# Rescheduling the operand-sum jobs on the GPSIMD queue between the mixer blocks and the up-projection cycles

A Trainium2 kernel in raw Bass, reviewed for correctness before it was run.

## The reference

~~~python
import jax, jax.numpy as jnp
from jax import lax
import numpy as np
D_MODEL = 1024
BATCH = 1
SEQ = 2048
DEPTH = 1
N_MIXERS = 4
EPS = 1e-6
D_FF = 4 * D_MODEL
A_CHUNK = 128
A_GROUPS = 8
A_WIDTH = D_MODEL
A_GDIM = A_WIDTH // A_GROUPS
B_WIDTH = D_MODEL
B_KSIZE = 3
C_WINDOWS = (2, 4, 8, 16)
C_GROUPS = len(C_WINDOWS)
C_GDIM = D_MODEL // C_GROUPS
D_HEADS = 16
D_LAT = 128
D_VDIM = D_MODEL // D_HEADS
D_IDX_HEADS = 8
D_IDX_DIM = 64
D_TOPK_MAX = 256
D_QBLOCK = 128
D_SPLITS = (D_HEADS * D_LAT,
            D_HEADS * D_LAT + D_LAT,
            D_HEADS * D_LAT + D_LAT + D_IDX_HEADS * D_IDX_DIM,
            D_HEADS * D_LAT + D_LAT + D_IDX_HEADS * D_IDX_DIM + D_IDX_DIM)
D_IN_COLS = D_SPLITS[-1] + D_IDX_HEADS
kernel_name = "hybrid_interleaved_sgu_conv_pool_dsa"
def _type_counts():
    return [sum(1 for i in range(DEPTH) if i % N_MIXERS == m) for m in range(N_MIXERS)]
def rmsnorm(x, g):
    xf = x.astype(jnp.float32)
    y = xf * lax.rsqrt(jnp.mean(xf * xf, axis=-1, keepdims=True) + EPS)
    return (y * g.astype(jnp.float32)).astype(x.dtype)
def mixer_chunked_sgu(h, w_in, v_g, w_s, b_s, w_out):
    bsz, L, _ = h.shape
    z = jax.nn.gelu(h @ w_in)
    u, v = jnp.split(z, 2, axis=-1)
    v = rmsnorm(v, v_g)
    n = L // A_CHUNK
    v = v.reshape(bsz, n, A_CHUNK, A_GROUPS, A_GDIM)
    causal = jnp.tril(jnp.ones((A_CHUNK, A_CHUNK), dtype=bool))
    ws = jnp.where(causal[None], w_s, jnp.zeros_like(w_s)).astype(v.dtype)
    s = jnp.einsum('gts,bnsgc->bntgc', ws, v) + b_s.T.astype(v.dtype)[None, None, :, :, None]
    s = s.reshape(bsz, L, A_WIDTH)
    return (u * s) @ w_out
def mixer_short_conv(h, w_in, conv_w, w_out):
    bg, cg, hv = jnp.split(h @ w_in, 3, axis=-1)
    z = cg * hv
    y = lax.conv_general_dilated(z, conv_w.astype(z.dtype), window_strides=(1,),
                                 padding=[(B_KSIZE - 1, 0)],
                                 dimension_numbers=('NWC', 'WIO', 'NWC'),
                                 feature_group_count=B_WIDTH)
    return (bg * y) @ w_out
def mixer_multiscale_pool(h, w_in, w_grp, scale):
    bsz, L, _ = h.shape
    z = h @ w_in
    zf = z.astype(jnp.float32).reshape(bsz, L, C_GROUPS, C_GDIM)
    cs = jnp.cumsum(zf, axis=1)
    cs = jnp.concatenate([jnp.zeros_like(cs[:, :1]), cs], axis=1)
    t = jnp.arange(L)
    pooled = []
    for g, w in enumerate(C_WINDOWS):
        lo = jnp.maximum(t + 1 - w, 0)
        seg = cs[:, 1:, g] - cs[:, lo, g]
        cnt = (t + 1 - lo).astype(jnp.float32)
        pooled.append(seg / cnt[None, :, None])
    pooled = jnp.stack(pooled, axis=2) - zf
    y = jnp.einsum('blgc,gcd->blgd', pooled.astype(z.dtype), w_grp)
    return y.reshape(bsz, L, D_MODEL) * scale
def mixer_dsa(h, w_in, kv_g, w_uv, w_out):
    bsz, L, _ = h.shape
    topk = min(D_TOPK_MAX, L // 4)
    q, c, qi, ki, wi = jnp.split(h @ w_in, list(D_SPLITS), axis=-1)
    q = q.reshape(bsz, L, D_HEADS, D_LAT)
    c = rmsnorm(c, kv_g)
    qi = qi.reshape(bsz, L, D_IDX_HEADS, D_IDX_DIM)
    wi = wi * (D_IDX_HEADS ** -0.5 * D_IDX_DIM ** -0.5)
    n_blk = L // D_QBLOCK
    key_pos = jnp.arange(L)
    def to_blocks(a):
        return a.reshape(bsz, n_blk, D_QBLOCK, *a.shape[2:]).swapaxes(0, 1)
    def block(args):
        qb, qib, wib, blk = args
        qpos = blk * D_QBLOCK + jnp.arange(D_QBLOCK)
        logits = jnp.einsum('bthd,bsd->bths', qib, ki)
        score = jnp.einsum('bths,bth->bts', jax.nn.relu(logits).astype(jnp.float32),
                           wib.astype(jnp.float32))
        causal = key_pos[None, :] <= qpos[:, None]
        score = jnp.where(causal[None], score, -jnp.inf)
        _, idx = lax.top_k(score, topk)
        kv_sel = jax.vmap(lambda cb, ib: cb[ib])(c, idx)
        valid = idx <= qpos[None, :, None]
        att = jnp.einsum('bthd,btkd->bthk', qb, kv_sel).astype(jnp.float32) * (D_LAT ** -0.5)
        att = jnp.where(valid[:, :, None, :], att, -jnp.inf)
        p = jax.nn.softmax(att, axis=-1).astype(c.dtype)
        return jnp.einsum('bthk,btkd->bthd', p, kv_sel)
    o = lax.map(block, (to_blocks(q), to_blocks(qi), to_blocks(wi), jnp.arange(n_blk)))
    o = o.swapaxes(0, 1).reshape(bsz, L, D_HEADS, D_LAT)
    o = jnp.einsum('blhc,hcv->blhv', o, w_uv).reshape(bsz, L, D_HEADS * D_VDIM)
    return o @ w_out
def channel_mlp(h, w1, w2):
    a = jax.nn.relu(h @ w1)
    return (a * a) @ w2
def setup_inputs(seed: int = 0) -> dict:
    key = jax.random.key(seed)
    ks = iter(jax.random.split(key, 32))
    nA, nB, nC, nD = _type_counts()
    f32 = jnp.float32
    def nrm(shape, scale):
        return jax.random.normal(next(ks), shape, f32) * scale
    def gain(shape):
        return 1.0 + 0.02 * jax.random.normal(next(ks), shape, f32)
    return {
        "x": jax.random.normal(next(ks), (BATCH, SEQ, D_MODEL), f32),
        "norm_mix_g": gain((DEPTH, D_MODEL)),
        "norm_mlp_g": gain((DEPTH, D_MODEL)),
        "final_g": gain((D_MODEL,)),
        "a_w_in": nrm((nA, D_MODEL, 2 * A_WIDTH), D_MODEL ** -0.5),
        "a_v_g": gain((nA, A_WIDTH)),
        "a_w_s": nrm((nA, A_GROUPS, A_CHUNK, A_CHUNK), A_CHUNK ** -0.5),
        "a_b_s": gain((nA, A_GROUPS, A_CHUNK)),
        "a_w_out": nrm((nA, A_WIDTH, D_MODEL), A_WIDTH ** -0.5),
        "b_w_in": nrm((nB, D_MODEL, 3 * B_WIDTH), D_MODEL ** -0.5),
        "b_conv_w": nrm((nB, B_KSIZE, 1, B_WIDTH), B_KSIZE ** -0.5),
        "b_w_out": nrm((nB, B_WIDTH, D_MODEL), B_WIDTH ** -0.5),
        "c_w_in": nrm((nC, D_MODEL, D_MODEL), D_MODEL ** -0.5),
        "c_w_grp": nrm((nC, C_GROUPS, C_GDIM, C_GDIM), C_GDIM ** -0.5),
        "c_scale": gain((nC, D_MODEL)),
        "d_w_in": nrm((nD, D_MODEL, D_IN_COLS), D_MODEL ** -0.5),
        "d_kv_g": gain((nD, D_LAT)),
        "d_w_uv": nrm((nD, D_HEADS, D_LAT, D_VDIM), D_LAT ** -0.5),
        "d_w_out": nrm((nD, D_HEADS * D_VDIM, D_MODEL), (D_HEADS * D_VDIM) ** -0.5),
        "mlp_w1": nrm((DEPTH, D_MODEL, D_FF), D_MODEL ** -0.5),
        "mlp_w2": nrm((DEPTH, D_FF, D_MODEL), D_FF ** -0.5),
    }
def reference(x, norm_mix_g, norm_mlp_g, final_g, a_w_in, a_v_g, a_w_s, a_b_s, a_w_out,
              b_w_in, b_conv_w, b_w_out, c_w_in, c_w_grp, c_scale,
              d_w_in, d_kv_g, d_w_uv, d_w_out, mlp_w1, mlp_w2):
    for i in range(DEPTH):
        m, j = i % N_MIXERS, i // N_MIXERS
        h = rmsnorm(x, norm_mix_g[i])
        if m == 0:
            y = mixer_chunked_sgu(h, a_w_in[j], a_v_g[j], a_w_s[j], a_b_s[j], a_w_out[j])
        elif m == 1:
            y = mixer_short_conv(h, b_w_in[j], b_conv_w[j], b_w_out[j])
        elif m == 2:
            y = mixer_multiscale_pool(h, c_w_in[j], c_w_grp[j], c_scale[j])
        else:
            y = mixer_dsa(h, d_w_in[j], d_kv_g[j], d_w_uv[j], d_w_out[j])
        x = x + y
        x = x + channel_mlp(rmsnorm(x, norm_mlp_g[i]), mlp_w1[i], mlp_w2[i])
    return rmsnorm(x, final_g)
_drawn_inputs = setup_inputs
def setup_inputs(seed=0):
    import zlib
    import numpy as np
    out = dict(_drawn_inputs(seed))
    spreads = {}
    factors = {'norm_mix_g': 3.306,
     'norm_mlp_g': 12.53,
     'final_g': 9.009,
     'a_v_g': 26.976,
     'a_b_s': 18.958}
    for name, (base, spread) in spreads.items():
        noise = np.random.default_rng([zlib.crc32(name.encode()), seed]).standard_normal(out[name].shape)
        drawn = base * np.exp(spread * noise) if base else spread * noise
        out[name] = __import__('jax').numpy.asarray(drawn.astype(out[name].dtype))
    for name, factor in factors.items():
        out[name] = (out[name] * factor).astype(out[name].dtype)
    return out
~~~

## The kernel before

This version passed the check below.

Parts that the change does not touch are left out, as marked.

~~~python
from contextlib import ExitStack
import concourse.bass as bass
from concourse import mybir
ALU = mybir.AluOpType
ACT = mybir.ActivationFunctionType
F32 = mybir.dt.float32
F32R = mybir.dt.float32r
BF16 = mybir.dt.bfloat16
P = 128
N = 512
EPS = 1e-6
SLOTS = 4
HI, LO = 0, 1
PASSES = ((HI, HI), (HI, LO), (LO, HI))
STEPS = 7
A11, A12, A21, A22, S2, S4, S3, S1 = range(8)
ACT_OPERAND = (A11, A12, S2, S1, S3, S4, A22)
B11, B12, B21, B22, T2, T1, T4, T3 = range(8)
WT_OPERAND = (B11, B21, T2, T1, T3, B22, T4)
def build(nc: bass.Bass, x, norm_mix_g, norm_mlp_g, final_g, a_w_in, a_v_g, a_w_s, a_b_s, a_w_out,
          mlp_w1, mlp_w2, out):
    _, L, D = x.shape
    F = mlp_w1.shape[2]
    G = a_w_s.shape[1]
    KD = D // P
    TT = N // P
    KU = 4
    BLOCKS = L // N
    PAIRS = BLOCKS // 2
    CHUNKS = F // (2 * N)
    assert D == 2 * N and G == KD == 8 and a_w_s.shape[2] == P and KU * P == N
    assert L == 4 * N and F == 4 * D
    UV, UU, UO, UNITS = 0, 4, 8, 12
    FIRST = BLOCKS * UNITS
    UP = PAIRS * CHUNKS
    CYCLES = 2 * UP
    LAST = CYCLES * STEPS
# ... lines 38 to 43 left out
    wsum = nc.dram_tensor("wsum", [2 * CHUNKS, P, 4, KU * N], F32, kind="Internal").ap()
    xs = nc.dram_tensor("xs", [PAIRS, P, 8, KU * N], F32, kind="Internal").ap()
    a2s = nc.dram_tensor("a2s", [UP, P, STEPS, KU * N], F32, kind="Internal").ap()
    x1s = nc.dram_tensor("x1s", [BLOCKS, P, TT, D], F32, kind="Internal").ap()
    ROW = 4 * D
    HALF = KD * N * 4
# ... lines 50 to 56 left out
    UNIT = KU * N * 4
    ring = region(2 * SLOTS * UNIT)
    AB = [region(2 * HALF) for _ in range(2)]
# ... lines 60 to 88 left out
    Y = [sb("Y0", [P, 2 * TT, D], F32, C1), sb("Y1", [P, 2 * TT, D], F32, X1)]
# ... lines 90 to 106 left out
    with ExitStack() as ctx:
        BANK = [[ctx.enter_context(nc.psum_tensor(f"bank{s}{j}", [P, N], F32)) for j in range(4)]
                for s in range(2)]
        def sem(name):
            return ctx.enter_context(nc.semaphore(name))
# ... lines 112 to 125 left out
        squares = sem("squares")
        x_ms_done, x_rstd_done = sem("x_ms_done"), sem("x_rstd_done")
        xn_ready = sem("xn_ready")
        hT_hi_done, hT_ready = sem("hT_hi_done"), sem("hT_ready")
        v_gelu, u_gelu = sem("v_gelu"), sem("u_gelu")
        v_ms_done, v_rstd_done = sem("v_ms_done"), sem("v_rstd_done")
        v_hi_done, v_ready = sem("v_hi_done"), sem("v_ready")
        mix_read, y_done = sem("mix_read"), sem("y_done")
        y_hi_done, y_ready = sem("y_hi_done"), sem("y_ready")
        x1_attn, x1_stored = sem("x1_attn"), sem("x1_stored")
        x1_ms_done, x1_rstd_done = sem("x1_ms_done"), sem("x1_rstd_done")
        x1n_ready, x1T_copied, x1T_stored = sem("x1n_ready"), sem("x1T_copied"), sem("x1T_stored")
        job_loaded, job_step, job_stored = sem("job_loaded"), sem("job_step"), sem("job_stored")
        act_read, dve_read = sem("act_read"), sem("dve_read")
        first_half, second_half = sem("first_half"), sem("second_half")
        a2_stored = [sem(f"a2_stored{s}") for s in range(2)]
        Y_loaded = [sem(f"Y_loaded{h}") for h in range(2 * PAIRS)]
        o_ms_done, o_rstd_done = sem("o_ms_done"), sem("o_rstd_done")
        out_ready, early_stored, stored = sem("out_ready"), sem("early_stored"), sem("stored")
        def number(q, h):
            return q * UNITS + h
        def done(w, j=3):
            return 4 * w + j + 1
        def x_squares(q):
            return (3 * q - 1) * TT if q else 0
        def v_squares(q):
            return (3 * q + 1) * TT
        def x1_squares(q):
            return v_squares(q) + (2 if q < BLOCKS - 1 else 1) * TT
        def o_squares(b):
            return x1_squares(BLOCKS - 1) + TT + b * 2 * TT
        def banks_read(g, j, by_act):
            n = sum(4 for i in range(g) if read_by_act(i) == by_act)
            return n + j + 1
        def read_by_act(g):
            return g < UP * STEPS and g % STEPS in (0, 2, 3, 6)
        w1_jobs = [("w", c, k) for c in range(CHUNKS) for k in range(KU)]
        w2_jobs = [("w", CHUNKS + c, k) for c in range(CHUNKS) for k in range(KU)]
        s_jobs = [[("s", b, k) for k in range(KU)] for b in range(PAIRS)]
        jobs = w1_jobs[:15] + s_jobs[0] + w1_jobs[15:] + s_jobs[1] + w2_jobs
        def sums_stored(kind, index):
            return 16 * (jobs.index((kind, index, KU - 1)) + 1)
        block = ctx.enter_context(nc.Block())
        @block.sync
        def _(sp):
            def load_w(w, src):
                if w >= SLOTS:
                    sp.wait_ge(products, done(w - SLOTS))
                sp.dma_start(w_raw[w % SLOTS][:, :, :], src).then_inc(w_loaded[w % SLOTS], 16)
            def unit(q, h):
                half = slice((h % 2) * KU, (h % 2 + 1) * KU)
                if h < UO:
                    c = (D if h < UU else 0) + (h // 2 % 2) * N
                    load_w(number(q, h), w_in_v[:, half, c:c + N])
                else:
                    c = (h - UO) // 2 * N
                    load_w(number(q, h), w_out_v[:, half, c:c + N])
            def input_tiles(q):
                for t in range(TT):
                    sp.dma_start(xin[:, t, :], x_v[q][:, t, :]).then_inc(xin_loaded[t], 16)
            def weight_operand(g):
                n, i = g // STEPS, g % STEPS
                chunk = n % CHUNKS + (CHUNKS if n >= UP else 0)
                op = WT_OPERAND[i]
                if op < T2:
                    src = (w1_v[chunk] if n < UP else w2_v[chunk - CHUNKS])
                    src = src[:, op // 2, :, op % 2 * N:(op % 2 + 1) * N]
                else:
                    sp.wait_ge(job_stored, sums_stored("w", chunk))
                    src = wsum[chunk][:, op - T2, :].rearrange("p (k f) -> p k f", f=N)
                load_w(FIRST + g, src)
            def data_operand(g):
                n, i = g // STEPS, g % STEPS
                op = ACT_OPERAND[i]
                if g >= SLOTS:
                    sp.wait_ge(products, done(FIRST + g - SLOTS))
                elif g < 2:
                    sp.wait_ge(mix_done, BLOCKS * G)
                else:
                    sp.wait_ge(products, done(FIRST - 1))
                if n < UP:
                    b = n // CHUNKS
                    if op < S2:
                        sp.wait_ge(x1T_stored, 16 * 4 * (b + 1))
                    else:
                        sp.wait_ge(job_stored, sums_stored("s", b))
                    src = xs[b][:, op, :]
                else:
                    for s in range(2):
                        sp.wait_ge(a2_stored[s], 16 * 2 * (n - UP + 1))
                    src = a2s[n - UP][:, i, :]
                sp.dma_start(a_raw[g % SLOTS][:, :, :], src.rearrange("p (k f) -> p k f", f=N))\
                    .then_inc(a_loaded[g % SLOTS], 16)
            input_tiles(0)
            unit(0, 0)
            sp.dma_start(ws_raw[:, :, :], a_w_s.rearrange("a g t s -> t (a g) s")).then_inc(ws_loaded, 16)
            for h in range(1, SLOTS):
                unit(0, h)
            sp.dma_start(bias_rows[:, :, :], a_b_s.partition_broadcast(P).rearrange("p a g t -> p (a g) t"))\
                .then_inc(bias_loaded, 16)
            sp.dma_start(x1[:, :, :], x_v[0]).then_inc(x1_loaded, 16)
            for q in range(BLOCKS):
                for h in range(SLOTS, 9):
                    unit(q, h)
                if q < BLOCKS - 1:
                    sp.wait_ge(v_ready, q * TT + TT)
                    input_tiles(q + 1)
                for h in range(9, UNITS):
                    unit(q, h)
                if q < BLOCKS - 1:
                    for h in range(SLOTS):
                        unit(q + 1, h)
                else:
                    for g in range(2):
                        weight_operand(g)
                        data_operand(g)
                    weight_operand(2)
                sp.wait_ge(x1_attn, (q + 1) * 2 * TT)
                sp.dma_start(x1s[q], x1[:, :, :]).then_inc(x1_stored, 16)
                if q < BLOCKS - 1:
                    sp.wait_ge(x1_stored, 16 * (q + 1))
                    sp.wait_ge(x1n_ready, (q + 1) * TT)
                    sp.dma_start(x1[:, :, :], x_v[q + 1]).then_inc(x1_loaded, 16)
            data_operand(2)
            for g in range(3, LAST):
                weight_operand(g)
                data_operand(g)
            for t in range(2 * TT):
                sp.wait_ge(out_ready, 2 * TT + t + 1)
                sp.dma_start(out_v[2 + t // TT][:, t % TT, :], Y[1][:, t, :]).then_inc(stored, 16)
            sp.wait_ge(early_stored, 16 * 2 * TT)
            sp.wait_ge(stored, 16 * 2 * TT)
        @block.gpsimd
        def _(pool):
            pool.memset(ident[:, :], 0.0).then_inc(ident_zero, 1)
            pool.wait_ge(ident_zero, 1)
            pool.affine_select(out=ident[:, :], in_=ident[:, :], compare_op=ALU.not_equal, fill=1.0,
                               base=0, pattern=[[-1, P]], channel_multiplier=1).then_inc(ident_done, 1)
            pool.memset(minus_half[:, :], -0.5).then_inc(half_done, 1)
            pool.memset(eps[:, :], EPS).then_inc(half_done, 1)
            pool.wait_ge(half_done, 2)
            def rstd(sq, before, ms, ms_done, r, r_done, n, tiles=TT):
                for t in range(tiles):
                    pool.wait_ge(squares, before + t + 1)
                    pool.tensor_tensor(ms[:, t:t + 1], sq[:, t:t + 1], eps[:, t:t + 1], ALU.add)\
                        .then_inc(ms_done, 1)
                    pool.wait_ge(ms_done, n * tiles + t + 1)
                    pool.tensor_tensor(r[:, t:t + 1], ms[:, t:t + 1], minus_half[:, t:t + 1], ALU.pow)\
                        .then_inc(r_done, 1)
            def add_up(n):
                kind, index, k = jobs[n]
                if n:
                    pool.wait_ge(job_stored, 16 * n)
                if kind == "w":
                    src = (w1_v[index] if index < CHUNKS else w2_v[index - CHUNKS])[:, :, k, :]
                    pool.dma_start(job[:, :, :].rearrange("p (h f) n -> p h (f n)", h=2), src)\
                        .then_inc(job_loaded, 16)
                else:
                    pool.wait_ge(x1T_stored, 16 * 4 * (index + 1))
                    pool.dma_start(job[:, :, :], xs[index][:, 0:4, k * N:(k + 1) * N]).then_inc(job_loaded, 16)
                pool.wait_ge(job_loaded, 16 * (n + 1))
                q0, q1, q2, q3 = (job[:, i, :] for i in range(4))
                s = 4 * n
                if kind == "w":
                    pool.tensor_tensor(q3, q3, q1, ALU.subtract).then_inc(job_step, 1)
                    pool.wait_ge(job_step, s + 1)
                    pool.tensor_tensor(q1, q1, q0, ALU.subtract).then_inc(job_step, 1)
                    pool.wait_ge(job_step, s + 2)
                    pool.tensor_tensor(q0, q3, q0, ALU.add).then_inc(job_step, 1)
                    pool.wait_ge(job_step, s + 3)
                    pool.tensor_tensor(q2, q2, q0, ALU.subtract).then_inc(job_step, 1)
                else:
                    pool.tensor_tensor(q3, q2, q3, ALU.add).then_inc(job_step, 1)
                    pool.wait_ge(job_step, s + 1)
                    pool.tensor_tensor(q2, q0, q2, ALU.subtract).then_inc(job_step, 1)
                    pool.wait_ge(job_step, s + 2)
                    pool.tensor_tensor(q0, q3, q0, ALU.subtract).then_inc(job_step, 1)
                    pool.wait_ge(job_step, s + 3)
                    pool.tensor_tensor(q1, q1, q0, ALU.subtract).then_inc(job_step, 1)
                pool.wait_ge(job_step, s + 4)
                to = wsum[index][:, :, k * N:(k + 1) * N] if kind == "w" else xs[index][:, 4:8, k * N:(k + 1) * N]
                pool.dma_start(to, job[:, :, :]).then_inc(job_stored, 16)
            rstd(x_sq, x_squares(0), x_ms, x_ms_done, x_rstd, x_rstd_done, 0)
            pool.wait_ge(ws_loaded, 16)
            pool.affine_select(out=ws_raw[:, :, :], in_=ws_raw[:, :, :], compare_op=ALU.is_ge, fill=0.0,
                               base=0, pattern=[[0, G], [-1, P]], channel_multiplier=1)\
                .then_inc(ws_masked, 1)
            n = 0
            def next_jobs(count):
                nonlocal n
                for _ in range(count):
                    if n < len(jobs):
                        add_up(n)
                        n += 1
            for q in range(BLOCKS):
                next_jobs(2)
                rstd(v_sq, v_squares(q), v_ms, v_ms_done, v_rstd, v_rstd_done, q)
                next_jobs(1)
                if q < BLOCKS - 1:
                    rstd(x_sq, x_squares(q + 1), x_ms, x_ms_done, x_rstd, x_rstd_done, q + 1)
                next_jobs(2)
                rstd(x1_sq, x1_squares(q), x1_ms, x1_ms_done, x1_rstd, x1_rstd_done, q)
            for c in range(UP):
                next_jobs(3 if 2 <= c < 6 else 2)
                for j in range(KU):
                    pool.wait_ge(second_half, 6 * (KU * c + j + 1))
                    pool.wait_ge(first_half, 4 * (KU * c + j + 1))
                    pool.dma_start(a2s[c].rearrange("p i (k f) -> p i k f", f=N)[:, :, j, :],
                                   sums[j % 2][:, :, :]).then_inc(a2_stored[j % 2], 16)
            every = 16 * 2 * UP
            pool.dma_start(Y[0][:, 0:TT, :], x1s[0]).then_inc(Y_loaded[0], 16)
            pool.wait_ge(a2_stored[0], every)
            pool.dma_start(Y[0][:, TT:2 * TT, :], x1s[1]).then_inc(Y_loaded[1], 16)
            pool.dma_start(final_g_rows[:, :], final_g.partition_broadcast(P)).then_inc(final_g_loaded, 16)
            pool.dma_start(Y[1][:, 0:TT, :], x1s[2]).then_inc(Y_loaded[2], 16)
            pool.wait_ge(a2_stored[1], every)
            pool.dma_start(Y[1][:, TT:2 * TT, :], x1s[3]).then_inc(Y_loaded[3], 16)
            for b in range(PAIRS):
                rstd(o_sq, o_squares(b), o_ms, o_ms_done, o_rstd, o_rstd_done, b, 2 * TT)
                if b == 0:
                    for t in range(2 * TT):
                        pool.wait_ge(out_ready, t + 1)
                        pool.dma_start(out_v[t // TT][:, t % TT, :], Y[0][:, t, :]).then_inc(early_stored, 16)
        @block.scalar
        def _(act):
            def split_w(w):
                act.wait_ge(w_loaded[w % SLOTS], 16 * (w // SLOTS + 1))
                act.activation(w_hi[w % SLOTS][:, :, :], w_raw[w % SLOTS][:, :, :], ACT.Copy)\
                    .then_inc(w_hi_done, 1)
            def split_a(g):
                act.wait_ge(a_loaded[g % SLOTS], 16 * (g // SLOTS + 1))
                act.activation(a_hi[g % SLOTS][:, :, :], a_raw[g % SLOTS][:, :, :], ACT.Copy)\
                    .then_inc(a_hi_done, 1)
            def gelu_v(q, half):
                for t in range(TT):
                    act.wait_ge(products, done(number(q, UV + 2 * half + 1), t))
                    act.activation(vf[:, t, half * N:(half + 1) * N], BANK[half][t][:, :],
                                   ACT.Gelu_apprx_tanh).then_inc(v_gelu, 1)
            def gelu_u(q, half):
                for j in range(4):
                    act.wait_ge(products, done(number(q, UU + 2 * half + 1), j))
                    act.activation(uT[:, 4 * half + j, :], BANK[half][j][:, :],
                                   ACT.Gelu_apprx_tanh).then_inc(u_gelu, 1)
            def square(row, sq, t, n):
                if n:
                    act.wait_ge(squares, n)
                act.activation(junk[:, :], row, ACT.Square, scale=D ** -0.5,
                               accum_out=sq[:, t:t + 1]).then_inc(squares, 1)
            def split_v(q):
                if q > 0:
                    act.wait_ge(x1T_stored, 16 * 2 * q)
                for t in range(TT):
                    act.wait_ge(v_rstd_done, q * TT + t + 1)
                    act.activation(vn[q % 2][HI][:, t, :], vf[:, t, :], ACT.Copy, scale=v_rstd[:, t:t + 1])\
                        .then_inc(v_hi_done, 1)
            def split_y(q, g):
                act.wait_ge(y_done, q * G + g + 1)
                act.activation(yT[q % 2][HI][:, g, :], uT[:, g, :], ACT.Copy).then_inc(y_hi_done, 1)
            def split_h(q, half):
                for j in range(4):
                    k = 4 * half + j
                    act.wait_ge(xT_done, q * KD + k + 1)
                    act.activation(hT[q % 2][HI][:, k, :], BANK[1 - half][j][:, :], ACT.Copy,
                                   scale=g_mix[:, k:k + 1]).then_inc(hT_hi_done, 1)
            def keep_x1T(q, half):
                for j in range(4):
                    k = 4 * half + j
                    act.wait_ge(x1T_done, q * KD + k + 1)
                    s = 1 if q == BLOCKS - 1 else 1 - half
                    act.activation(x1T[q][:, k, :], BANK[s][j][:, :], ACT.Copy,
                                   scale=g_mlp[:, k:k + 1]).then_inc(x1T_copied, 1)
                act.wait_ge(x1T_copied, q * KD + 4 * half + 4)
                op = 2 * (q % 2) + half
                act.dma_start(xs[q // 2][:, op, :].rearrange("p (k f) -> p k f", f=N),
                              x1T[q][:, 4 * half:4 * half + 4, :]).then_inc(x1T_stored, 16)
            def block_act(q, last):
                w = number(q, 0)
                split_w(w + 2)
                split_w(w + 3)
                if q > 0:
                    keep_x1T(q - 1, 0)
                gelu_v(q, 0)
                split_w(w + 4)
                split_w(w + 5)
                if q > 0:
                    keep_x1T(q - 1, 1)
                gelu_v(q, 1)
                for t in range(TT):
                    act.wait_ge(v_gelu, q * 2 * TT + TT + t + 1)
                    square(vf[:, t, :], v_sq, t, v_squares(q) + t)
                split_w(w + 6)
                split_v(q)
                split_w(w + 7)
                gelu_u(q, 0)
                split_w(w + 8)
                if not last:
                    for t in range(TT):
                        act.wait_ge(xin_loaded[t], 16 * (q + 2))
                        square(xin[:, t, :], x_sq, t, x_squares(q + 1) + t)
                split_w(w + 9)
                gelu_u(q, 1)
                for g in range(G):
                    split_y(q, g)
                    if g == 3:
                        split_w(w + 10)
                if not last:
                    split_h(q + 1, 0)
                split_w(w + 11)
                split_w(w + 12)
                if not last:
                    split_h(q + 1, 1)
                else:
                    split_a(0)
                split_w(w + 13)
                for t in range(TT):
                    act.wait_ge(x1_attn, q * 2 * TT + TT + t + 1)
                    square(x1[:, t, :], x1_sq, t, x1_squares(q) + t)
            for i, g in enumerate((norm_mix_g, norm_mlp_g, a_v_g)):
                act.dma_start(gain_rows[i * KD:(i + 1) * KD, :],
                              g.rearrange("a (k p) -> (a k) p", p=P)).then_inc(gains_loaded, 16)
            for t in range(TT):
                act.wait_ge(xin_loaded[t], 16)
                square(xin[:, t, :], x_sq, t, t)
            split_h(0, 0)
            split_w(0)
            split_h(0, 1)
            split_w(1)
            for s in range(2):
                act.wait_ge(ws_T, 4 * s + 4)
                act.activation(wsT[HI][:, 4 * s:4 * s + 4, :], BANK[1][s][:, :], ACT.Copy)\
                    .then_inc(wsT_hi_done, 1)
            for q in range(BLOCKS):
                block_act(q, q == BLOCKS - 1)
            split_a(1)
            def keep_bank(g, j, to, func=ACT.Copy):
                act.wait_ge(products, done(FIRST + g, j))
                act.activation(to, BANK[g % 2][j][:, :], func).then_inc(act_read, 1)
            def finish_first(c, j):
                f = 4 * (KU * c + j)
                if KU * c + j >= 2:
                    act.wait_ge(a2_stored[j % 2], 16 * (2 * c + j // 2))
                elif j == 1:
                    act.wait_ge(x1T_stored, 16 * 2 * BLOCKS)
                act.wait_ge(dve_read, banks_read(c * STEPS + 5, j, False))
                act.activation(c11[:, j, :], c11[:, j, :], ACT.Relu).then_inc(first_half, 1)
                act.activation(c12[:, j, :], c12[:, j, :], ACT.Relu).then_inc(first_half, 1)
                act.wait_ge(first_half, f + 1)
                act.activation(sums[j % 2][:, 0, :], c11[:, j, :], ACT.Square).then_inc(first_half, 1)
                act.wait_ge(first_half, f + 2)
                act.activation(sums[j % 2][:, 1, :], c12[:, j, :], ACT.Square).then_inc(first_half, 1)
            def ahead(g, which):
                if g + 2 < LAST:
                    if which:
                        split_a(g + 2)
                    else:
                        split_w(FIRST + g + 2)
            def out_squares(b, h):
                g = (UP + (b + 1) * CHUNKS) * STEPS - 2 + h
                for j in range(TT):
                    act.wait_ge(dve_read, banks_read(g, j, False))
                    square(Y[b][:, h * TT + j, :], o_sq, h * TT + j, o_squares(b) + h * TT + j)
            for g in range(LAST):
                c, i = g // STEPS, g % STEPS
                up = c < UP
                ahead(g, 0)
                if g == 1:
                    keep_x1T(BLOCKS - 1, 0)
                if g == 3:
                    keep_x1T(BLOCKS - 1, 1)
                    act.wait_ge(x1_stored, 16 * BLOCKS)
                if i == 0 and 0 < c <= UP:
                    finish_first(c - 1, 2)
                    if up:
                        act.wait_ge(first_half, 4 * (KU * (c - 1) + 3))
                        keep_bank(g, 0, c11[:, 0, :])
                    ahead(g, 1)
                    finish_first(c - 1, 3)
                    if up:
                        act.wait_ge(first_half, 4 * KU * c)
                        for j in range(1, KU):
                            keep_bank(g, j, c11[:, j, :])
                elif up and i in (0, 2, 3):
                    to = {0: c11, 2: c12, 3: c22}[i]
                    if i == 3 and c:
                        act.wait_ge(second_half, 6 * KU * c)
                    keep_bank(g, 0, to[:, 0, :])
                    ahead(g, 1)
                    for j in range(1, KU):
                        keep_bank(g, j, to[:, j, :])
                elif up and i == 6:
                    for j in range(KU):
                        if c:
                            act.wait_ge(second_half, 6 * KU * c)
                        keep_bank(g, j, r21[:, j, :], ACT.Relu)
                        if j < 2:
                            finish_first(c, j)
                        if j == 0:
                            ahead(g, 1)
                else:
                    ahead(g, 1)
                if c == CYCLES - CHUNKS and i == 1:
                    out_squares(0, 0)
                    out_squares(0, 1)
            out_squares(1, 0)
# ... lines 530 to 841 left out
_INS = ["x", "norm_mix_g", "norm_mlp_g", "final_g", "a_w_in", "a_v_g", "a_w_s", "a_b_s", "a_w_out",
        "mlp_w1", "mlp_w2"]
def kernel(**inputs):
# ... lines 845 to 849 left out
    for name in _INS:
        a = np.ascontiguousarray(inputs[name])
        arrays[f"in_{name}"] = a
        args.append(nc.dram_tensor(f"in_{name}", a.shape, mybir.dt.from_np(a.dtype),
                                   kind="ExternalInput").ap())
    out = nc.dram_tensor("out", inputs["x"].shape, F32, kind="ExternalOutput").ap()
# ... lines 856 to 859 left out
~~~

## The change

The MLP uses a seven-product Strassen-like scheme whose weight sums and up-projection data sums are computed by GPSIMD as a list of 40 jobs, interleaved with the small reciprocal-root work each mixer block needs. The change moves more of these jobs into the mixer phase, seven per block instead of five. The up-projection cycles then need only a uniform two jobs each, which leaves GPSIMD freer to store the squared activations promptly. Job order, buffers and semaphore thresholds stay as they are.

~~~diff
--- before.py
+++ after.py
@@ -322,12 +322,12 @@
                 rstd(v_sq, v_squares(q), v_ms, v_ms_done, v_rstd, v_rstd_done, q)
                 next_jobs(1)
                 if q < BLOCKS - 1:
                     rstd(x_sq, x_squares(q + 1), x_ms, x_ms_done, x_rstd, x_rstd_done, q + 1)
-                next_jobs(2)
+                next_jobs(4)
                 rstd(x1_sq, x1_squares(q), x1_ms, x1_ms_done, x1_rstd, x1_rstd_done, q)
             for c in range(UP):
-                next_jobs(3 if 2 <= c < 6 else 2)
+                next_jobs(2)
                 for j in range(KU):
                     pool.wait_ge(second_half, 6 * (KU * c + j + 1))
                     pool.wait_ge(first_half, 4 * (KU * c + j + 1))
                     pool.dma_start(a2s[c].rearrange("p i (k f) -> p i k f", f=N)[:, :, j, :],
~~~

## The check

The check is the build for the chip, then a run in the instruction-level simulator with its race detector on. The run must end, and the outputs must be finite and agree with the reference within bounds. The ways it can end:

A. it passes
B. a data race: two accesses to the same memory (SBUF, PSUM or DRAM) that nothing orders, a PSUM bank conflict among them
C. a semaphore race: a wait that different increments can meet, or an increment or clear that is not ordered with a wait and can change what the wait sees
D. deadlock or hang: instructions wait on each other for ever, whether the build finds the cycle, the simulator stops, or the run times out
E. NaN or inf turns up in an output or on the way
F. wrong values: finite, but they differ from the reference by more than the check allows
G. a read of memory that was never written or still holds another tile's data, or an access out of bounds
H. the build refuses the kernel: no space, an operand or instruction that the hardware rules do not allow, or a check of the builder such as low-precision accumulation
I. the chip stops the program with an error

## The review, before the run

**Sizes.** D=1024, N=512, L=2048 and F=4096 give BLOCKS=4, PAIRS=2, CHUNKS=4, KU=4, TT=4, UP=8. `jobs = w1_jobs[:15] + s_jobs[0] + w1_jobs[15:] + s_jobs[1] + w2_jobs` has 40 entries:
- 0–14 are w1.
- 15–18 are s0.
- 19 is the last w1.
- 20–23 are s1.
- 24–39 are w2.

**Job schedule (highest risk).** The pool queue is in order, so a wait inside `add_up` holds back every later `rstd`.

Before the change, each block ran 2+1+2 = 5 jobs. Block 3 therefore ended at job 19, and s1 began only in the `for c in range(UP)` loop, after every mixer `rstd`.

After the change, each block runs 2+1+4 = 7 jobs:
- q=0 runs jobs 0–6.
- q=1 runs jobs 7–13.
- q=2 runs 14 and 15, then 16, then 17–20.
- q=3 would run 21–27.

**s0 in q=2 (jobs 15–18).** These wait for `x1T_stored` ≥ 64, which is blocks 0 and 1. `keep_x1T(1, 0)` and `keep_x1T(1, 1)` run in `block_act(2)` before the v squares. They depend on the x1 `rstd` of q=1, which the pool has already issued. This is safe.

**s1 in q=2 (job 20).** It executes `pool.wait_ge(x1T_stored, 16 * 4 * (index + 1))` with index 1, so it needs 128. Each `keep_x1T` adds 16 and there are two per block, so 128 needs all four blocks. At this point the pool has not issued `rstd(x1_sq, x1_squares(2), ...)`, which follows `next_jobs(4)`. It has also issued nothing of q=3.

The visible ACT code closes the cycle:
- `keep_x1T(BLOCKS - 1, 0)` runs at g == 1, after `block_act(3)` in program order.
- `block_act(3)` contains `split_v(3)`, which does `act.wait_ge(v_rstd_done, q * TT + t + 1)` with a first threshold of 13.
- The pool has supplied only 12, for q=0 to 2. The next four come from the q=3 `rstd(v_sq, ...)`, behind job 20.

ACT most likely stops even earlier. `keep_x1T(2, 0)` needs `x1T_done` ≥ 17, and the transposes of block 2 follow from normalised rows that need `x1_rstd_done` above 8. Either way `x1T_stored` stays below 128, at 64 if ACT stops at `keep_x1T(2, 0)`, and `job_stored` at 320.

SP then sticks at `sp.wait_ge(x1n_ready, (q + 1) * TT)` for q=2. PE and DVE run out of inputs. No other engine can raise `x1T_stored`, because its only visible increments are on ACT's DMA.

**Job buffer.** `job` is a single buffer. Each job waits `job_stored` ≥ 16·n before reloading it, and the four steps are chained by `job_step`. The change does not affect this, and the region was already in use from q=0.

**Sums against consumers.** `sums_stored` uses `jobs.index`, so its thresholds follow list order, not schedule. Earlier completion is harmless to these waits.

**Semaphore sharing on `x1T_stored`.** `split_v(q)` waits for 32·q before ACT issues the next block's stores. The threshold 64 therefore cannot be met by block 2's increments. The threshold 128 is the grand total.

**Count of jobs.** 28 + 2·8 exceeds 40, but `if n < len(jobs)` stops the excess, so no job is lost or repeated.

**Races or NaN before the stop.** Jobs 0–19 touch the same DRAM and SBUF ranges behind the same waits as before. s0 only moves from q=3 to q=2, with its own guard intact. Shapes, operands, numerics and allocation are unchanged, so the build has nothing new to refuse.

**Least trusted place.** `next_jobs(4)` at q=2, placed ahead of the x1 `rstd` of the same block.

Chances: A 2%, B 1%, C 1%, D 94%, E 0.5%, F 0.5%, G 0.5%, H 0.5%, I 0%.

Forecast: D.

## The result

The version deadlocked.

~~~text
DeadlockException: Deadlock detected!
simulate(): machine quiescent with 56 timeline(s) still parked — deadlock:
  core 0 I-1360: parked on SemWait { wait: SyncWait { sync_type: semaphore, id: 156, ant_name: Some("x1T_stored"), wait_mode: sem_ge_imm, wait_value: Some(128), wait_reg: None }, receive_overhead_ns: 8 }
  core 0 I-2316: parked on SemWait { wait: SyncWait { sync_type: semaphore, id: 115, ant_name: Some("x1T_done"), wait_mode: sem_ge_imm, wait_value: Some(17), wait_reg: None }, receive_overhead_ns: 8 }
  core 0 I-2318: parked on DeviceAcquire { device: Engine { engine: Activation, component: WAIT_STAGE }, role: OTHER, parts: DeviceParts { mask: 65535, mode: 0 } }
  core 0 I-2320: parked on DeviceAcquire { device: Engine { engine: Activation, component: WAIT_STAGE }, role: OTHER, parts: DeviceParts { mask: 65535, mode: 0 } }
  core 0 I-2322: parked on DeviceAcquire { device: Engine { engine: Activation, component: WAIT_STAGE }, role: OTHER, parts: DeviceParts { mask: 65535, mode: 0 } }
  core 0 I-2324: parked on DeviceAcquire { device: Engine { engine: Activation, component: WAIT_STAGE }, role: OTHER, parts: DeviceParts { mask: 65535, mode: 0 } }
  core 0 I-242: parked on SemWait { wait: SyncWait { sync_type: semaphore, id: 154, ant_name: Some("x1n_ready"), wait_mode: sem_ge_imm, wait_value: Some(12), wait_reg: None }, receive_overhead_ns: 0 }
  core 0 I-3944: parked on SemWait { wait: SyncWait { sync_type: semaphore, id: 153, ant_name: Some("x1_rstd_done"), wait_mode: sem_ge_imm, wait_value: Some(9), wait_reg: None }, receive_overhead_ns: 7 }
  core 0 I-3946: parked on DeviceAcquire { device: Engine { engine: DVE, component: WAIT_STAGE }, role: OTHER, parts: DeviceParts { mask: 65535, mode: 0 } }
  core 0 I-3948: parked on DeviceAcquire { device: Engine { engine: DVE, component: WAIT_STAGE }, role: OTHER, parts: DeviceParts { mask: 65535, mode: 0 } }
  core 0 I-3950: parked on DeviceAcquire { device: Engine { engine: DVE, component: WAIT_STAGE }, role: OTHER, parts: DeviceParts { mask: 65535, mode: 0 } }
  core 0 I-3952: parked on DeviceAcquire { device: Engine { engine: DVE, component: WAIT_STAGE }, role: OTHER, parts: DeviceParts { mask: 65535, mode: 0 } }
  core 0 I-3954: parked on DeviceAcquire { device: Engine { engine: DVE, component: WAIT_STAGE }, role: OTHER, parts: DeviceParts { mask: 65535, mode: 0 } }
  core 0 I-3956: parked on DeviceAcquire { device: Engine { engine: DVE, component: WAIT_STAGE }, role: OTHER, parts: DeviceParts { mask: 65535, mode: 0 } }
[cut]
~~~

## The repair

A later version passed the same check. Against the failing version:

~~~diff
--- before.py
+++ after.py
@@ -156,19 +156,19 @@
             return x1_squares(BLOCKS - 1) + TT + b * 2 * TT
         def banks_read(g, j, by_act):
             n = sum(4 for i in range(g) if read_by_act(i) == by_act)
             return n + j + 1
         def read_by_act(g):
             return g < UP * STEPS and g % STEPS in (0, 2, 3, 6)
         w1_jobs = [("w", c, k) for c in range(CHUNKS) for k in range(KU)]
         w2_jobs = [("w", CHUNKS + c, k) for c in range(CHUNKS) for k in range(KU)]
         s_jobs = [[("s", b, k) for k in range(KU)] for b in range(PAIRS)]
-        jobs = w1_jobs[:15] + s_jobs[0] + w1_jobs[15:] + s_jobs[1] + w2_jobs
+        jobs = w1_jobs + w2_jobs[:1] + s_jobs[0] + w2_jobs[1:8] + s_jobs[1] + w2_jobs[8:]
         def sums_stored(kind, index):
             return 16 * (jobs.index((kind, index, KU - 1)) + 1)
         block = ctx.enter_context(nc.Block())
         @block.sync
         def _(sp):
             def load_w(w, src):
                 if w >= SLOTS:
                     sp.wait_ge(products, done(w - SLOTS))
                 sp.dma_start(w_raw[w % SLOTS][:, :, :], src).then_inc(w_loaded[w % SLOTS], 16)
~~~

## Why

**Lines at fault.** The change turns the third call in the block loop into `next_jobs(4)`, while the list stays `jobs = w1_jobs[:15] + s_jobs[0] + w1_jobs[15:] + s_jobs[1] + w2_jobs`. In that list job 20 is `("s", 1, 0)`, the first sum over the second pair of blocks.

Seven jobs per block means jobs 0–6 at q=0, 7–13 at q=1, then 14–15, 16 and 17–20 at q=2. Job 20 is therefore the last job of the third call at q=2. With the former five jobs per block it was the first job of the `for c in range(UP)` loop, after every mixer `rstd`.

**Order in the code.** On the pool queue the waiter comes first. Job 20 executes `pool.wait_ge(x1T_stored, 16 * 4 * (index + 1))` with index 1, a threshold of 128. Behind it stands `rstd(x1_sq, x1_squares(q), ...)` for q=2, and all `rstd` calls of q=3.

`x1T_stored` rises by 16 for each `keep_x1T`, two per block, so 128 needs all four blocks. Blocks 0 and 1 give 64.

**The cycle.**
- Pool waits for the stores that ACT issues for blocks 2 and 3.
- ACT is at `keep_x1T(q - 1, 0)` inside `block_act(3)`, waiting for `x1T_done` to reach 2·8+0+1 = 17, the printed value.
- `x1T_done` is raised in code that is left out. The message shows a wait for `x1_rstd_done` of 9, with instructions queued behind it at DVE's wait stage.
- The ninth increment of `x1_rstd_done` is the first one of the q=2 x1 `rstd`, which stands behind job 20 on the pool queue.

SP's wait for `x1n_ready` 12 is `(q + 1) * TT` at q=2 and is a consequence.

Two other visible lines can wait for `x1T_stored` at 128: `finish_first` on ACT and `data_operand` on SP. Both lie later in their engines' programs than the waits where ACT and SP are parked. Of the visible waits, the printed 128 can therefore be only pool's.

The visible code closes the cycle even without the left-out links. The last two stores, at g == 1 and g == 3, follow `split_v(3)`, which needs `v_rstd_done` of 13. That increment too is behind job 20.

**The repair.** Its one changed line is `jobs = w1_jobs + w2_jobs[:1] + s_jobs[0] + w2_jobs[1:8] + s_jobs[1] + w2_jobs[8:]`. It puts s0 at 17–20 and s1 at 28–31. The mixer phase still runs 4·7 = 28 jobs, so s1 begins with the first call at c=0, after every mixer `rstd`.

Index 28 is the earliest that should work with this schedule (27 was not run). A job 27 of that kind would run at q=3 ahead of the x1 `rstd` of block 3, on which 128 depends if block 3 follows the same chain as block 2.

This is a cure: the wait is kept, and what it needs now comes before it. The consumers follow, because `sums_stored` computes from `jobs.index`; the s1 threshold moves from 384 to 512.

Moving s0 from 15–18 to 17–20 and putting `w1_jobs[15]` ahead of it do not matter for the deadlock. Pool reached job 20 in the failing run, so s0's wait for 64 had been met. Keeping the old first 20 jobs and placing eight w2 jobs before s1 should serve as well (not run). The `next_jobs(2)` in the up loop was never reached and stays in the passing version.

**Not settled.** The exact chain from the DVE wait to `x1T_done` lies in code left out, and the message is cut.

## On a chip

Yes, it would hang on a chip: pool's wait can be met only by work that depends on instructions behind it in pool's own in-order stream. The Trainium skill's "Debugging Trainium Hangs" lists an unsatisfiable set of semaphore waits among the usual causes, with the execute ending in a timeout status. The code supplies the cycle; no chip run is shown.

## The review in hindsight

The forecast was right, and so was the place: "`next_jobs(4)` at q=2, placed ahead of the x1 `rstd` of the same block." The step that decided it was numbering the 40 jobs, dealing them out seven per block, and evaluating the wait of the job that landed at q=2: threshold 128 against 64 available.

The review also closed the cycle through visible code only, with `split_v(3)` and the thirteenth `v_rstd_done`, so the verdict did not hang on the left-out PE and DVE code. ACT did not get that far in the run. The review said so in "ACT most likely stops even earlier", and its predicted values agree with the message: `x1T_done` 17, `x1_rstd_done` above 8, and SP at `x1n_ready` for q=2.

One phrase is loose. "PE and DVE run out of inputs" leaves open where DVE stops; the message has instructions held at DVE's wait stage beside the `x1_rstd_done` wait for 9, the missing `rstd` itself. This does not affect the result.

## What to carry to other kernels

When a count of background jobs per trip changes on an in-order queue, number the jobs again and write down which trip each one lands in. For every job that waits on another engine, evaluate its threshold and check that whatever this queue must itself supply to reach it, directly or through other engines, stands earlier on the queue. Thresholds computed from a list's order move with the jobs for their consumers, which serves here because each job waits until the one before is stored; they say nothing about whether the jobs' own waits can be met at their new place.
